# A change to a kernel

A Trainium2 kernel in raw Bass. Each change is traced through the code before it is run; then its result is given, and at the end why.

## The inputs

From the reference program:

~~~python
D_MODEL = 1024
BATCH = 1
SEQ = 512
DEPTH = 4
N_MIXERS = 3
EPS = 1e-6
D_FF = -(-8 * D_MODEL // (3 * 256)) * 256
FOURIER_GROUP = 128
N_FOURIER_GROUPS = D_MODEL // FOURIER_GROUP
S5_GROUP = 16
S5_GROUPS = D_MODEL // S5_GROUP
S5_STATE = 64
S5_DT_MIN = 1e-3
S5_DT_MAX = 1e-1
HEAD_DIM = 64
HEADS_PER_GROUP = D_MODEL // HEAD_DIM
DILATED_GROUPS = ((128, 1), (512, 4), (2048, 16))
N_ATTN_GROUPS = len(DILATED_GROUPS)
N_ATTN_HEADS = N_ATTN_GROUPS * HEADS_PER_GROUP
QKV_WIDTH = N_ATTN_GROUPS * 3 * HEADS_PER_GROUP * HEAD_DIM
ATTN_OUT = HEADS_PER_GROUP * HEAD_DIM
NUM_BUCKETS = 32
MAX_DISTANCE = 1024
N_LAYERS_A = (DEPTH + 2) // 3
N_LAYERS_B = (DEPTH + 1) // 3
N_LAYERS_C = DEPTH // 3
DEPTH_2 = 1
D_MIX = D_MODEL
D_GROUP = D_MIX // 4
N_HEADS = D_GROUP // HEAD_DIM
Q_BLOCK = 128
RWKV_LORA = 32
CONV_WIDTH = 4
LRU_C = 8.0
RMS_EPS = 1e-6
GN_EPS = 64e-5
N_RWKV_SHIFT = 3 * D_GROUP + 2 * RWKV_LORA
N_IN = 14 * D_GROUP + N_HEADS + 2 * RWKV_LORA
def setup_inputs(seed=0):
    out = dict(first_inputs(seed))
    for name, value in second_inputs(seed + 1).items():
        if name != "x":
            out[name + "_2"] = value
    return out
def setup_inputs(seed=0):
    import zlib
    import numpy as np
    out = dict(_drawn_inputs(seed))
    spreads = {}
    factors = {'s5_lambda_re': 64.0,
     'attn_q_gain': 6.541,
     'attn_k_gain': 6.848,
     'b_forget_2': 39.56,
     'rwkv_w2_2': 8.0,
     'rwkv_a0_2': 8.0,
     'rwkv_a2_2': 8.0,
     'rwkv_k_k_2': 8.0,
     'rwkv_k_a_2': 6.366,
     'rwkv_ln_g_2': 7.051,
     'rwkv_ln_b_2': 27.792,
     'lru_conv_b_2': 4.42,
     'lru_b_a_2': 64.0,
     'lru_b_x_2': 64.0}
    for name, (base, spread) in spreads.items():
        noise = np.random.default_rng([zlib.crc32(name.encode()), seed]).standard_normal(out[name].shape)
        drawn = base * np.exp(spread * noise) if base else spread * noise
        out[name] = jnp.asarray(drawn.astype(out[name].dtype))
    for name, factor in factors.items():
        out[name] = (out[name] * factor).astype(out[name].dtype)
    return out
~~~

## The kernel

This version passes the check below. Parts that the changes do not touch are left out, as marked.

~~~python
from contextlib import ExitStack
import numpy as np
import concourse.bass as bass
from concourse import mybir
F32 = mybir.dt.float32
R32 = mybir.dt.float32r
ALU = mybir.AluOpType
ACT = mybir.ActivationFunctionType
AX = mybir.AxisListType.X
RAWS = 2
SLOTS = 3
UT = 16
# ... lines 13 to 66 left out
def act(q, out, a, f, *w, scale=1.0, bias=0.0, accum=None):
# ... lines 68 to 73 left out
    if accum is not None:
        return q.op(lambda e: e.activation(out, a, f, bias=bias, scale=scale, accum_out=accum), *w)
    return q.op(lambda e: e.activation(out, a, f, bias=bias, scale=scale), *w)
# ... lines 77 to 90 left out
    def next(self, hold=False):
        while self.banks[self.n % len(self.banks)].held:
            self.n += 1
        b = self.banks[self.n % len(self.banks)]
        self.n += 1
        b.held = hold
        return b
# ... lines 98 to 123 left out
    def sb(self, ctx, name, shape, dt=F32):
        self.ntmp += 1
        return ctx.enter_context(self.nc.sbuf_tensor(f"{name}_{self.ntmp}", shape, dt))
# ... lines 127 to 185 left out
        self.C, self.at, self.u = C, UT, None
# ... lines 187 to 189 left out
    def next(self):
        if self.at == UT:
            self.u = self.C.unit()
            self.at = 0
        a = self.at
        self.at += 1
        h, l, ready, i = self.u
        return h[:, a * 128:a * 128 + 128], l[:, a * 128:a * 128 + 128], ready, (i if self.at == UT else None)
def gemm(C, T, out, rhs, nk, bg=()):
    tok = None
    for k in range(nk):
        if k in bg:
            C.bg()
        h, l, ready, last = T.next()
# ... lines 204 to 215 left out
        S.tsq = act(C.AC, S.ssq[:, :], S.x[:, 0, :], ACT.Square, tok, S.ssqfree)
# ... lines 217 to 219 left out
        S.tsq = S.sqfree[b] = tt(C.DV, S.ssq[:, :], S.ssq[:, :], S.sq[b][:, :], ALU.add, a, S.tsq)
def rstd(C, S):
    b = C.mb.next()
    p = mmt(C.PE, b.ap, S.ones[:, :], S.ssq[:, :], True, True, S.tsq, b.free)
    S.ssqfree = p
    a = act(C.AC, S.rs[:, :], b.ap, ACT.Ln, p, S.rsfree, scale=1.0 / 1024, bias=S.eps[:, :])
    b.free = a
    return act(C.AC, S.rs[:, :], S.rs[:, :], ACT.Exp, a, scale=-0.5)
def norm_tiles(C, S, g):
    r = rstd(C, S)
    S.ht = []
    for k in range(8):
# ... lines 232 to 237 left out
        S.htffree[i] = d
        S.ht.append([c, d])
        S.rsfree = a
        yield
# ... lines 242 to 244 left out
def add_x(C, S, m, out, p, last=True, nxt=None):
# ... lines 246 to 249 left out
    if nxt is not None:
        gained(C, S, m, nxt, t)
# ... lines 252 to 257 left out
        S.ht = []
    S.ht.append([c, d])
def project(C, S, T, rhs, nxt=None, first=0):
    for m in range(first, 8):
        b = C.gb.next()
        C.PE.wait(b.free)
        p = gemm(C, T, b.ap, rhs, 8)
        add_x(C, S, m, b, p, nxt=nxt)
        C.bg()
    return p
def ffn(C, S, T):
    r = rstd(C, S)
    NH = 11
    with ExitStack() as st:
        ah = C.sb(st, "ah", [128, NH, 512], R32)
        al = C.sb(st, "al", [128, NH, 512], R32)
        sg = [C.sb(st, f"sg{i}", [128, 512]) for i in range(2)]
        af = sg
        afree = [None, None]
        down = None
        for half in range(2):
            at = []
            for j in range(NH):
# ... lines 281 to 284 left out
                pg = gemm(C, T, bg.ap, rhs, 8)
                C.bg()
                C.PE.wait(bu.free)
                pu = gemm(C, T, bu.ap, rhs, 8)
                if half == 1 and j == NH - 1:
                    S.hfree = pu
                bg.free = a = tt(C.DV, sg[i][:, :], bg.ap, S.rs[:, :], ALU.mult, pg, r, afree[i])
                a = act(C.AC, sg[i][:, :], sg[i][:, :], ACT.Silu, a)
                m = tt(C.DV, af[i][:, :], sg[i][:, :], bu.ap, ALU.mult, a, pu)
# ... lines 294 to 300 left out
            for m in range(8):
                b = C.gb.next()
                C.PE.wait(b.free)
                down = gemm(C, T, b.ap, lambda k: (ah[:, k, :], al[:, k, :], at[k]), NH, (5,))
# ... lines 305 to 307 left out
def fourier(C, S, T, g, nxt):
    tiles = norm_tiles(C, S, g)
    with ExitStack() as st:
# ... lines 311 to 372 left out
        S.hfree = hfree
        C.release(cs[3], p)
        C.release(sn[3], p)
        project(C, S, T, lambda k: (mh[:, k, :], ml[:, k, :], yt[k]), nxt)
# ... lines 377 to 388 left out
def s5_prep(C, S, st):
# ... lines 390 to 402 left out
    yield
    if True:
# ... lines 405 to 420 left out
        yield
# ... lines 422 to 427 left out
        yield
        p = p1
        for i in range(2, 9):
# ... lines 431 to 433 left out
            if i % 2:
                yield
        yield
# ... lines 437 to 442 left out
        yield
# ... lines 444 to 450 left out
              cp(D, S.l8[:, 1, 0, :], pw[:, 1, 8, :], p), ts(D, S.l8[:, 1, 1, :], pw[:, 1, 8, :], -1.0, None, ALU.mult, None, p)]
        yield
        for i in range(8):
            w = cmul(C, D, pw[:, 0, i, :], pw[:, 1, i, :], pw[:, 0, i, :], pw[:, 1, i, :], u[5], u[6], u, f, ends, e8)
            f = w
            if i % 2:
                yield
        for i in range(8):
            for hf, s in ((0, 7 - i), (1, i)):
                ends.append(cp(P, G[64 * hf:64 * hf + 64, :, i, :], pw[64 * hf:64 * hf + 64, :, s, :], w))
        S.l8t = e8
        yield
    bl = C.lane(); ol = C.lane(); wl = C.lane(); kl = C.lane()
    bfree = [ends[-1], w]
    cefree = wnfree = [ends[-1], w]
    wtfree = tkfree = None
    tfree = [ends[-1], w]
    for pc in range(16):
        b = bl.dma(C.SP, bc[:, :, :, :], d["s5bc"][pc], bfree)
        done = []
        for (tab, ns, cr, ci, out, fr) in ((E, 10, 2, 3, ce, cefree), (G, 8, 0, 1, wn, wnfree)):
            n = 4 * ns * 16
            v = [t.rearrange("p (g s x) -> p g s x", g=4, s=ns) for t in (t1[:, 0:n], t2[:, 0:n])]
            er, ei = (tab[:, r, :, 4 * pc:4 * pc + 4].rearrange("p s (g x) -> p g s x", x=1)
                      .broadcast_to([128, 4, ns, 16]) for r in range(2))
            xr, xi = (bc[:, r, :, :].rearrange("p g (s x) -> p g s x", s=1).broadcast_to([128, 4, ns, 16])
                      for r in (cr, ci))
            o = [out[:, r, :, :, :] for r in range(2)]
            a = tt(D, v[0], xr, er, ALU.mult, b, tfree, ends[-1])
            c = tt(P, v[1], xi, ei, ALU.mult, b, tfree)
            a = tt(D, o[0], v[0], v[1], ALU.subtract, a, c, fr)
            c = tt(P, v[1], xi, er, ALU.mult, a)
            e = tt(D, v[0], xr, ei, ALU.mult, a)
            if tab is E:
                f = stt(D, out[:, 1, :, :, :].rearrange("p g s x -> p (g s x)"), t1[:, 0:n], -1.0, t2[:, 0:n],
                        ALU.mult, ALU.subtract, e, c)
            else:
                f = tt(D, o[1], v[0], v[1], ALU.add, e, c)
            tfree = [f]
            done.append([a, f])
            yield
        yield
        bfree = f
        ct, wk = done
        un, hf = pc // 2, pc % 2
        dst = d["sO"][un].rearrange("p (g r x) -> p g r x", g=8, r=2)
        for r in range(2):
            o = ol.dma(C.SP, dst[:, 4 * hf:4 * hf + 4, r, :],
                       ce[:, r, :, 1:9, :].rearrange("p g s x -> p g (s x)"), ct)
        ba, bb = C.mb.next(), C.mb.next()
        PE.wait(ba.free, bb.free, ct, wk)
        for g in range(4):
            oa, ob = ba.ap[0:16, 128 * g:128 * g + 128], bb.ap[0:16, 128 * g:128 * g + 128]
            for r in range(2):
                mm(PE, oa, wn[0:64, r, g, 7, :], ce[0:64, r, g, 0:8, :], r == 0, r == 1)
            for r in range(2):
                pm = mmt(PE, ob, wn[64:128, r, g, 0, :], ce[64:128, r, g, 2:10, :], r == 0, r == 1)
        va = ba.ap[0:16, :].rearrange("p (g s x) -> p g s x", g=4, s=8)
        vb = bb.ap[0:16, :].rearrange("p (g s x) -> p g s x", g=4, s=8)
        a = act(A, tk[:, :, 7:15, :], va, ACT.Copy, pm, wtfree)
        c = act(A, tk[:, :, 0:7, :], vb[:, :, 0:7, :], ACT.Copy, pm, wtfree)
        e = tt(D, tk[:, :, 7, :], tk[:, :, 7, :], vb[:, :, 7, :], ALU.add, a, c)
        ba.free, bb.free = a, e
        tkfree = kl.dma(C.SP, d["sK"][:, 960 * pc:960 * pc + 960], wt[0:16, :, :, :].rearrange("p g r x -> p (g r x)")[:, 0:960], e)
        yield
        for r in range(2):
            b4 = C.mb.next()
            PE.wait(b4.free)
            for g in range(4):
                pm = trt(PE, b4.ap[:, 128 * g:128 * g + 128], wn[:, r, g, :, :].rearrange("p s x -> p (s x)"), S.ident)
            b4.free = wc = act(A, wt[:, :, r, :], b4.ap.rearrange("p (g x) -> p g x", g=4), ACT.Copy, pm, tkfree)
        wnfree = pm
        cefree = [pm, o]
        wtfree = wl.dma(C.SP, d["sW"][un][:, 1024 * hf:1024 * hf + 1024], wt[:, :, :, :].rearrange("p g r x -> p (g r x)"), wc)
        yield
    tl = C.lane()
    src = d["sK"].rearrange("q (g x) -> q g x", g=64)
    for t in range(8):
        dst = d["sT"][:, 16 * t:16 * t + 16, :].rearrange("u q (g x) -> q u g x", g=16)
        for un in range(4):
# ... lines 531 to 537 stand in the diff
    C.load(C.used + 1)
    with ExitStack() as st:
        U = C.sb(st, "U", [128, 64, 64])
        H = C.sb(st, "H", [128, 64, 2, 64])
        hf = [C.sb(st, f"hf{i}", [128, 2, 8, 64]) for i in range(2)]
        dsk = C.sb(st, "dsk", [128, 64])
        s1 = C.sb(st, "s1", [128, 2, 2, 64])
        dl = C.lane()
# ... lines 546 to 552 stand in the diff
        ut = []
        z = mset(P, H[:, 0, :, :], 0.0)
        def two(gg):
            return slice(64 * gg, min(64 * gg + 128, 512))
        def pair(t, gg):
            return t[:, gg:min(gg + 2, 8), :].rearrange("p g m -> p (g m)")
        def chunks(un):
            w, _, ready, idx = C.unit()
            wv = w[:, :].rearrange("p (g r x) -> p g r x", g=8, r=2)
            bs = [C.gb.next(), C.gb.next()]
            PE.wait(bs[0].free, bs[1].free, ut[un], ready)
            for gg in range(8):
                for ri in range(2):
                    pm = mmt(PE, bs[ri].ap[:, two(gg)], wv[:, gg, ri, :], pair(U[:, 8 * un:8 * un + 8, :], gg), True, True)
            C.release(idx, pm)
            C.load(idx + 2)
            for ri in range(2):
                pv = bs[ri].ap.rearrange("p (g m) -> p m g", g=8)
                o = H[:, 1:64, ri, 8 * un:8 * un + 8]
                act(A, o[0:64], pv[0:64, 0:63, :], ACT.Copy, pm)
                b = act(A, o[64:128], pv[64:128, 63:0:-1, :], ACT.Copy, pm)
                bs[ri].free = b
            return b
        def same(un):
            w, _, ready, idx = C.unit()
            wv = w[:, :].rearrange("p (g x) -> p g x", g=16)
            for h in range(2):
                b = C.gb.next()
                PE.wait(b.free, ready)
                for gg in range(8):
                    gi = 16 * un + 8 * h
                    pm = mmt(PE, b.ap[:, two(gg)], wv[:, 8 * h + gg, :], pair(U[:, gi:gi + 8, :], gg), True, True)
                uv = U[:, 16 * un + 8 * h:16 * un + 8 * h + 8, :]
                ds = dsk[:, 16 * un + 8 * h:16 * un + 8 * h + 8].rearrange("p (g m) -> p g m", m=1).broadcast_to([128, 8, 64])
                a = tt(P, uv, uv, ds, ALU.mult, pm, dk)
                ytok.append((b, uv, a))
            C.release(idx, pm)
            C.load(idx + 2)
        def same_in():
            b, uv, a = ytok[len(yadd)]
            b.free = tt(D, uv, uv, b.ap.rearrange("p (g m) -> p g m", g=8), ALU.add, a)
            yadd.append(b.free)
        at = [1, 1]
        last = [None, None]
        def step(*halves):
            toks = {}
            for n in halves:
                a0, a1 = 32 * n, 32 * n + 32
                pr = H[:, at[n] - 1:at[n], :, a0:a1].broadcast_to([128, 2, 2, 32])
                toks[n] = tt(D, s1[:, :, :, a0:a1], pr, S.l8[:, :, :, a0:a1], ALU.mult, last[n], S.l8t)
            for n in halves:
                a0, a1 = 32 * n, 32 * n + 32
                toks[n] = tt(D, s1[:, 0, :, a0:a1], s1[:, 0, :, a0:a1], H[:, at[n], :, a0:a1], ALU.add, toks[n])
            for n in halves:
                a0, a1 = 32 * n, 32 * n + 32
                last[n] = tt(D, H[:, at[n], :, a0:a1], s1[:, 0, :, a0:a1], s1[:, 1, ::-1, a0:a1], ALU.add, toks[n])
                at[n] += 1
        hfree = [None, None]
        yl = [C.lane(), C.lane()]
        ylanes = [C.lane() for _ in range(4)]
        yf = [None] * 4
        gf = [None] * 2
        ld = []
        S.ht = []
        def outputs(un):
            i = un % 2
            w, _, ready, idx = C.unit()
            wv = w[:, :].rearrange("p (g r x) -> p g r x", g=8, r=2)
            for ri in range(2):
                for p0, sl in ((0, slice(0, 64)), (64, slice(63, None, -1))):
                    o, s_ = hf[i][p0:p0 + 64, ri, :, :].rearrange("p g m -> p m g"), H[p0:p0 + 64, sl, ri, 8 * un:8 * un + 8]
                    hc = act(A, o, s_, ACT.Copy, last[un // 4], hfree[i])
            b = C.gb.next()
            PE.wait(b.free, ready, hc)
            for gg in range(8):
                for ri in range(2):
                    pm = mmt(PE, b.ap[:, two(gg)], wv[:, gg, ri, :], pair(hf[i][:, ri, :, :], gg), ri == 0, ri == 1)
            hfree[i] = pm
            C.release(idx, pm)
            C.load(idx + 2)
            for _ in range(5):
                if at[1] < 64:
                    step(1)
            uv = U[:, 8 * un:8 * un + 8, :]
            b.free = y = tt(D, uv, uv, b.ap.rearrange("p (g m) -> p g m", g=8), ALU.add, pm, yadd[un])
            ld.append(yl[i].dma(C.SP, d["yx"][un], uv.rearrange("p g m -> p (g m)"), y))
        def back_load(un):
            i = un % 4
            yx = d["yx"][un].rearrange("(t q) (g m) -> g q t m", q=16, m=64)
            for g_ in range(8):
                tok = ylanes[i].dma(C.SP, yb[i][16 * g_:16 * g_ + 16, :].rearrange("p (t m) -> p t m", t=8), yx[g_],
                                    ld[un], yf[i])
            yt.append(tok)
        def back(un):
            i = un % 4
            a = act(A, gb[un % 2][:, :], yb[i][:, :].rearrange("p (t m) -> p m t", t=8), ACT.Gelu_apprx_tanh, yt[un], gf[un % 2])
            yf[i] = a
            c = act(A, S.hh[:, un, :], gb[un % 2][:, :], ACT.Copy, a, S.hfree)
            gf[un % 2] = tt(D, S.hl[:, un, :], gb[un % 2][:, :], S.hh[:, un, :].bitcast(F32), ALU.subtract, c, S.hfree)
            S.ht.append([c, gf[un % 2]])
        ytok, yadd, yt = [], [], []
        for k in range(9):
            if k < 8:
                i = k % 2
                v = lambda t: t.rearrange("p (m t) -> p m t", t=8)
                a = stt(D, S.ht_f[i][:, :].rearrange("p (t m) -> p m t", t=8), v(S.x[:, k, :]),
                        S.gains[:, 8 * g + k:8 * g + k + 1], v(S.rs[:, :]), ALU.mult, ALU.mult, r, fr[i], S.htffree[i])
                fr[i] = lanes[i].dma(C.SP, d["hx"][k], S.ht_f[i][:, :], a)
                sent = fr[i]
            if k:
                hx = d["hx"][k - 1].rearrange("(g q) (t m) -> t q g m", q=16, t=8)
                l = ulanes[(k - 1) % 4]
                for t in range(8):
                    tok = l.dma(C.SP, U[16 * t:16 * t + 16, 8 * k - 8:8 * k, :], hx[t], before)
                ut.append(tok)
            before = sent
            if 2 <= k <= 5:
                last[0] = [z, chunks(k - 2)]
        S.rsfree = a
        S.htffree = list(fr)
        D.serial = 0
        for un in range(4, 8):
            last[1] = [z, chunks(un)]
            for _ in range(5):
                step(0)
        for un in range(4):
            same(un)
            for _ in range(2):
                for _ in range(6):
# ... lines 682 to 687 stand in the diff
                C.stage(C.used)
            if un:
                back_load(un - 1)
            if un > 2:
                back(un - 3)
            D.serial = 2 * (un >= 3)
        back_load(7)
        back(5)
# ... lines 696 to 702 stand in the diff
            rhs = lambda k: (S.hh[:, k, :], S.hl[:, k, :], S.ht[k])
            PE.wait(bv.free)
            pv = gemm(C, T, bv.ap, rhs, 8)
            PE.wait(bg.free)
            pg = gemm(C, T, bg.ap, rhs, 8)
            a = act(A, sg[i][:, :], bg.ap, ACT.Sigmoid, pg, sf[i])
            bg.free = a
            b = tt(D, sg[i][:, :], sg[i][:, :], bv.ap, ALU.mult, a, pv)
            bv.free = b
            sf[i] = tt(D, S.x[:, m, :], S.x[:, m, :], sg[i][:, :], ALU.add, b)
            square_in(C, S, m, sf[i])
        S.hfree = pg
        for m in range(8):
            gained(C, S, m, nxt, None)
        C.fence()
BW = [383, 255, 255]
BO = [0, 383, 638]
BN = 896
def bias_rows(C, S, st):
    d = C.dram
# ... lines 723 to 733 stand in the diff
        p = mmt(C.PE, b.ap[0:16, 0:BW[g]], rb[:, 16 * g:16 * g + 16], oh[:, sl], True, True, t, b.free)
        b.free = v = tt(C.DV, vec[:, sl], b.ap[0:16, 0:BW[g]], mk[:, sl], ALU.add, p)
    l = C.lane()
    for g in range(3):
# ... lines 738 to 743 stand in the diff
    n = (1, 4, 4)[g]
    if n == 1:
        return ap
    return ap.rearrange("p (c i) -> p i c", c=n) if b else ap.rearrange("p (i c) -> p i c", c=n)
def attention(C, S, T, g_, nxt):
    D, A, P, PE = C.DV, C.AC, C.PO, C.PE
    d = C.dram
    norm(C, S, g_)
    with ExitStack() as st:
        mst = C.sb(st, "mst", [128, 3, 4, 16])
        den = C.sb(st, "den", [128, 3, 4, 16])
        nmx = C.sb(st, "nmx", [128, 2, 8])
        gq = C.sb(st, "gq", [128, 6])
        ln = C.lane()
        tg = ln.dma(C.SP, gq[:, :], d["qkg"], C.ft)
        tg = ts(D, gq[:, 0:3], gq[:, 0:3], 0.125, None, ALU.mult, None, tg)
        with ExitStack() as s2:
            V = C.sb(s2, "V", [128, 5, 1024])
            qk = [[C.sb(s2, f"qk{i}{j}", [128, 512]) for j in range(2)] for i in range(2)]
            Pm = [C.sb(s2, f"Pm{i}", [128, 2, 4, 256]) for i in range(2)]
            PT = [C.sb(s2, f"PT{i}", [128, 512]) for i in range(4)]
            rr = S.ht_f
            os_ = [C.sb(s2, f"os{i}", [128, 512]) for i in range(2)]
            bias = C.sb(s2, "bias", [128, 16, 256])
            blane = C.lane()
            olane = [C.lane() for _ in range(2)]
            ofree = [None, None]
            qkfree = [[None, None], [None, None]]
            pmfree = [None, None]
            ptfree = [None] * 4
            rrfree = S.htffree
            nmfree = [None, None]
            vfree = None
            lastbias = C.ft
            od = []
            stages = {}
            btok = {}
            vtok = {}
            npt = [0]
            def load_bias(g):
                w = 256 if g == 0 else 128
                return blane.dma(C.SP, bias[:, :, 0:w], toeplitz(C, g, w), lastbias, S.brow)
            def values(g):
                nonlocal vfree
                if g == 0:
                    spans = [(0, 64), (64, 128), (192, 128), (320, 128), (448, 64)]
                    views = [lambda t, a=a, n=n: t[:, a:a + n] for a, n in spans]
                    rows = [n for _, n in spans]
                else:
                    views = [lambda t, r=r: t.rearrange("p (i c) -> p c i", c=4)[:, r, :] for r in range(4)]
                    rows = [128] * 4
                toks = []
                for cb in range(4):
                    wh, wl, ready, idx = C.unit()
                    for j, (view, n) in enumerate(zip(views, rows)):
                        b = C.gb.next()
                        o = b.ap[0:n, 0:256]
                        PE.wait(b.free, ready)
                        for k in range(8):
                            rh, rl = wh[:, 256 * k:256 * k + 256], wl[:, 256 * k:256 * k + 256]
                            mm(PE, o, view(S.hh[:, k, :]), rh, k == 0, False, S.ht[k])
                            mm(PE, o, view(S.hh[:, k, :]), rl, False, False)
                            p = mmt(PE, o, view(S.hl[:, k, :]), rh, False, k == 7)
                        q = A if j % 2 else D
                        dst = V[0:n, j, 256 * cb:256 * cb + 256]
                        b.free = act(A, dst, o, ACT.Copy, p, vfree) if j % 2 else cp(D, dst, o, p, vfree)
                        toks.append(b.free)
                    C.release(idx, p)
                vtok[g] = [toks[-1], toks[-2]]
            def qkgemm(s):
                g, c = s
                i = c % 2
                bq, bk = C.gb.next(), C.gb.next()
                out = []
                for j, b in enumerate((bq, bk)):
                    PE.wait(b.free)
                    p = gemm(C, T, b.ap, lambda k: (S.hh[:, k, :], S.hl[:, k, :], S.ht[k]), 8)
                    a = act(A, S.sq[j][:, :], b.ap, ACT.Square, p, S.sqfree[j])
                    out.append((b, a, p))
                stages[s] = out
                return p
            def headnorm(s, j):
# ... lines 826 to 833 left out
                a = act(A, rr[j][:, :], n.ap, ACT.Ln, p, rrfree[j], scale=1.0 / 64, bias=S.eps)
# ... lines 835 to 841 left out
            def scores(s):
# ... lines 843 to 850 left out
                for h in range(2):
# ... lines 852 to 854 left out
                    for b0 in range(0, 4, per):
# ... lines 856 to 862 left out
                        if g == 0 and b0 == 0:
                            u = [tt(D, Pm[i][:, h, 0, 64:256], b.ap[:, 64:256], bias[:, hd, 64:256], ALU.add, p, btok[g], pmfree[i]),
                                 tt(D, Pm[i][:, h, 3, 0:192], b.ap[:, 256:448], bias[:, hd, 0:192], ALU.add, p)]
# ... lines 866 to 868 left out
                        else:
                            x0, x1 = bl[0], bl[-1] + 1
                            bb = bias[:, hd:hd + 1, 0:w].broadcast_to([128, len(bl), w])
# ... lines 872 to 879 left out
                    for x in range(4):
                        lo, hi = (64, 256) if g == 0 and x == 0 else (0, 192) if g == 0 and x == 3 else (0, w)
                        e = act(A, Pm[i][:, h, x, lo:hi], Pm[i][:, h, x, lo:hi], ACT.Exp, neg,
                                bias=nmx[:, i, 4 * h + x:4 * h + x + 1], accum=den[:, g, x, hd:hd + 1])
# ... lines 884 to 961 left out
        with ExitStack() as s2:
# ... lines 963 to 1002 left out
            def take_in(k):
                for m in range(4):
                    h, l, ready, last = T.next()
# ... lines 1006 to 1035 left out
            for m in range(4):
                acc[m].held = False
                add_x(C, S, m, acc[m], p, nxt=nxt)
            project(C, S, T, lambda k: (mh[:, k, :], ml[:, k, :], yt[k]), nxt, 4)
# ... lines 1040 to 1042 left out
def mixers(C, S, T, g_):
# ... lines 1044 to 1047 left out
    with ExitStack() as st:
# ... lines 1049 to 1088 left out
        def proj():
            b = C.gb.next(True)
            PE.wait(b.free)
            p = gemm(C, T, b.ap, hrhs, 8, (4,))
# ... lines 1093 to 1101 left out
        z_ = act(A, cum[64:68, :], lo[64:68, 1:513], ACT.Identity, a, tld, bias=pr[64:68, BF:BF + 1])
# ... lines 1103 to 1107 left out
        e = act(A, f, f, ACT.Ln, e, bias=1.0)
# ... lines 1109 to 1112 left out
        def rwkv(pp, rk_v):
# ... lines 1114 to 1127 left out
            yield
            b = take(C.mb.next())
            p = pmm(b, 0, b.ap, w2a[0:32, 128 * pp:128 * pp + 128], lo[0:32, 1:513], True, True, tlo)
            y0 = act(A, a_[:, :], b.ap, ACT.Sigmoid, p, wait0, bias=p1(W0 + pp))
# ... lines 1132 to 1134 left out
            ta = act(A, b_[:, :], b.ap, ACT.Sigmoid, p, bias=p1(A0 + pp))
# ... lines 1136 to 1148 left out
            yield
# ... lines 1150 to 1165 left out
            yield
            outs = []
            for l, r, o, mi in ((be, ka, LT, 7), (kp, ka, MT, 7), (be, rh, NB, 6), (kp, rh, NK, 6)):
# ... lines 1169 to 1178 left out
                yield
# ... lines 1180 to 1188 left out
            yield
# ... lines 1190 to 1203 left out
            for n in range(1, 6):
# ... lines 1205 to 1207 left out
                yield
# ... lines 1209 to 1214 left out
                yield
# ... lines 1216 to 1218 left out
            yield
# ... lines 1220 to 1227 left out
            yield
            s_ = mset(D, ST[0][:, :], 0.0, wait0)
            Y = take(C.gb.next(True))
            for c in range(8):
# ... lines 1232 to 1242 left out
                yield
# ... lines 1244 to 1255 left out
                yield
# ... lines 1257 to 1263 left out
            yield
            b = take(C.mb.next())
            p = pmm(b, 0, b.ap, S.bones, XT[:, :], True, True, q)
            b.free = q = act(A, XT[:, :], b.ap, ACT.Ln, p, scale=1.0 / 64, bias=epg)
# ... lines 1268 to 1271 left out
            yield
# ... lines 1273 to 1284 left out
        x1 = act(A, rp[:, 0:2], rp[:, 0:2], ACT.Ln, x1, bias=1.0)
        x2 = ts(D, rp[:, 2:4], pr[:, LM:LM + 2], 0.0, 8.0, ALU.min, ALU.mult, tld)
        x2 = stt(D, rp[:, 4:6], rp[:, 0:2], -8.0, rp[:, 2:4], ALU.mult, ALU.add, x1, x2)
        def lru(got, ends):
            lfree = None
            for n in range(2):
# ... lines 1291 to 1301 left out
                yield
                gt = []
                for w, dst, bias in ((n, rg, BA), (2 + n, ig, BX)):
                    b = take(C.mb.next())
                    p = pmm(b, 0, b.ap, lw[:, w, :], xc, True, True, y, tlw)
                    b.free = x = act(A, dst, b.ap, ACT.Sigmoid, p, lfree, bias=p1(bias + n))
# ... lines 1308 to 1312 left out
                yield
# ... lines 1314 to 1317 left out
                yield
# ... lines 1319 to 1322 left out
                yield
# ... lines 1324 to 1334 left out
        while lgen in C.bgs:
# ... lines 1336 to 1338 left out
        S.ssqfree = S.rsfree = gated(7, S.x2[1][:, :], lfree)
# ... lines 1340 to 1351 left out
        def attend(kind, between=None):
# ... lines 1353 to 1365 left out
            for pp in range(2):
# ... lines 1367 to 1374 left out
                def score(h, x):
# ... lines 1376 to 1385 left out
                    if kind == 0:
# ... lines 1387 to 1394 left out
                        yield
                        y = act(A, w[:, 0:n], w[:, 0:n], ACT.Exp, m, bias=rp[:, c0:c0 + 1], accum=rp[:, c1:c1 + 1])
# ... lines 1397 to 1399 left out
                    else:
# ... lines 1401 to 1403 left out
                        y = act(A, e1, e1, ACT.Ln, y, bias=1.0)
                        b.held = True
                        yield
# ... lines 1407 to 1415 left out
                    yield h, x, i, y
# ... lines 1417 to 1452 left out
                if between and pp == 0:
                    between()
            state["v"] = p
        def between():
# ... lines 1457 to 1459 left out
            T.skip(second[2][1])
            C.bgs.append(rwkv(1, second))
            C.bg()
        attend(0, between)
# ... lines 1464 to 1471 left out
        S.ht = yt
        S.htffree = [(PE.sem, PE.n)] * 2
        S.sqfree = [(D.sem, D.n)] * 2
        project(C, S, T, hrhs)
# ... lines 1476 to 1521 left out
def _s5(I):
# ... lines 1523 to 1528 left out
    ds = I["s5_d"][0].reshape(64, 16).T
# ... lines 1530 to 1540 left out
def _bias_consts():
# ... lines 1542 to 1549 left out
    mk = np.zeros((16, 896), np.float32)
    o = 0
    for n, mid, dil, step in ((383, 191, 1, 1), (255, 127, 4, 1), (255, 127, 4, 4)):
# ... lines 1553 to 1556 left out
        mk[:, o:o + n] = np.where(ok, 0, -1e30)
# ... lines 1558 to 1562 left out
    return oh, mk, sel
def _w_in(w):
# ... lines 1565 to 1567 left out
    fq, fk, fv, fg, ff, sq, sk, sv, sg, rw, rg, lx, lg = (w[:, a:b] for a, b in zip(o, o[1:]))
# ... lines 1569 to 1575 left out
    return np.concatenate([_units(_tiles(np.concatenate([low, rkv(0), lx], 1))), _units(_tiles(np.concatenate([fg, sg, rg, lg], 1))),
                           v(fv), qk(fq, fk)[0:1], _units(_tiles(rkv(1))), qk(fq, fk)[1:2], v(sv), qk(sq, sk)])
def _params(I):
    p = np.zeros((128, 40), np.float32)
    def put(c, a, n):
        p[:, c:c + n] = a.reshape(n, 128).T
# ... lines 1582 to 1593 left out
    c = np.zeros((128, 15, 64), np.float32)
    s, t = np.meshgrid(np.arange(64), np.arange(64), indexing="ij")
    for n in range(6):
        m = 1 << n
        c[:, n] = np.concatenate([((s // (2 * m) == t // (2 * m)) & (s % (2 * m) < m) & (t % (2 * m) >= m))] * 2)
    c[:, 6] = np.concatenate([s <= t] * 2)
    c[:, 7] = np.concatenate([s < t] * 2)
    c[:, 8] = np.concatenate([s == t] * 2)
    q, k = np.meshgrid(np.arange(128), np.arange(128), indexing="ij")
    c[:, 9:11] = np.where(k > q, -1e30, 0).reshape(128, 2, 64)
    c[:, 11:13] = np.where(k >= q, -1e30, 0).reshape(128, 2, 64)
    c[:, 13:15] = (k < q).reshape(128, 2, 64)
    return c
WEIGHTS = (("dft", 2), ("f0", 4), ("ffn0", 33), ("glu", 8), ("ffn1", 33), ("qkv", 36), ("wo", 4), ("ffn2", 33),
           ("f3", 4), ("ffn3", 33), ("win", 15), ("wout2", 4))
class State:
    pass
def two_model_stack(nc, d):
    off, n = {}, 0
    for name, k in WEIGHTS:
        off[name] = n
        n += k
    for nm, shape in (("sW", [8, 128, 2048]), ("sT", [4, 128, 2048]), ("sO", [8, 128, 2048]), ("sK", [16, 64 * 240]),
                      ("hx", [8, 128, 512]), ("yx", [8, 128, 512]), ("sB", [16, 128 * BN]), ("sA", [24, 128, 512])):
        d[nm] = nc.dram_tensor(nm, shape, F32).ap()
    ctx = ExitStack()
    with ctx:
        C = Core(nc, ctx, d)
        S = State()
        S.x = C.sb(ctx, "x", [128, 8, 512])
        S.hh = C.sb(ctx, "hh", [128, 8, 512], R32)
        S.hl = C.sb(ctx, "hl", [128, 8, 512], R32)
        S.ssq = C.sb(ctx, "ssq", [128, 512])
        S.rs = C.sb(ctx, "rs", [128, 512])
        S.sq = [C.sb(ctx, f"sq{i}", [128, 512]) for i in range(2)]
        S.ht_f = [C.sb(ctx, f"htf{i}", [128, 512]) for i in range(2)]
        S.gains = C.sb(ctx, "gains", [128, 80])
        S.cst = C.sb(ctx, "cst", [128, 384])
        S.cdh = C.sb(ctx, "cdh", [128, 256], R32)
        S.cdl = C.sb(ctx, "cdl", [128, 256], R32)
        S.l8 = C.sb(ctx, "l8", [128, 2, 2, 64])
        ep = C.sb(ctx, "eps", [128, 2])
        S.eps, S.epg = ep[:, 0:1], ep[:, 1:2]
        S.ident, S.ones, S.bones = S.cst[:, 0:128], S.cst[:, 128:256], S.cst[:, 256:384]
        S.ssqfree = S.rsfree = S.hfree = None
        S.sqfree, S.htffree = [None, None], [None, None]
        S.x2 = [S.ssq, S.rs]
        def add(*names):
            for i in range(off[names[0]], off[names[-1]] + dict(WEIGHTS)[names[-1]]):
                C.units.append((d["w"][i], True, None))
        T = Tiles(C)
        cl = C.lane()
        tx = [C.lane().dma(C.SP, S.x[:, m, :], d["xT"][m]) for m in range(8)]
        cd = S.ht_f[0][:, 0:256]
        cl.dma(C.SP, S.cst[:, :], d["cst"])
        cl.dma(C.SP, S.gains[:, :], d["gains"])
        tc = cl.dma(C.SP, cd, d["cd"])
        add("dft", "ffn0")
        C.load(1)
        for m in range(8):
            square_in(C, S, m, tx[m])
        for q in (C.PE, C.AC, C.DV, C.PO):
            q.wait(tc)
        te = mset(C.PO, S.eps, 1e-6)
        a = act(C.AC, S.cdh[:, :], cd, ACT.Copy, te)
        S.cdt = tt(C.DV, S.cdl[:, :], cd, S.cdh[:, :].bitcast(F32), ALU.subtract, a)
        S.htffree = [S.cdt, None]
        C.stage(1)
        pst = ExitStack()
        C.bgs.append(s5_prep(C, S, pst))
        C.bg()
        fourier(C, S, T, 0, 4)
        ffn(C, S, T)
        while C.bgs:
            C.bg()
        C.fence(S.prep)
        pst.close()
        for nm, k in (("sW", 8), ("sT", 4), ("sO", 8)):
            for i in range(k):
                C.units.append((d[nm][i], False, S.prep))
# ... lines 1674 to 1682 stand in the diff
        ffn(C, S, T)
        fourier(C, S, T, 3, 7)
        ffn(C, S, T)
        mixers(C, S, T, 8)
        C.SP.wait(last_norm(C, S, 9))
        block = ctx.enter_context(nc.Block())
        @block.sync
        def _(e):
            C.SP.play(e)
        @block.scalar
        def _(e):
            C.AC.play(e)
        @block.vector
        def _(e):
            C.DV.play(e)
        @block.gpsimd
        def _(e):
            C.PO.play(e)
        @block.tensor
        def _(e):
            C.PE.play(e)
def _cst():
    c = np.zeros((128, 384), np.float32)
    c[:, 0:128] = np.eye(128)
    c[:, 128:256] = 1
    c[:64, 256:320] = 1
    c[64:, 320:384] = 1
    return c
def _arrays(I):
    dft, cd = _dft()
    oh, mk, sel = _bias_consts()
    w = np.concatenate([
        dft, _units(_tiles(I["fnet_w_out"][0])), _ffn(I["ffn_w_gate_up"][0], I["ffn_w_down"][0]), _glu(I["s5_w_glu"][0]),
        _ffn(I["ffn_w_gate_up"][1], I["ffn_w_down"][1]), _qkv(I["attn_w_qkv"][0]), _units(_turned(_tiles(I["attn_w_o"][0]))),
        _ffn(I["ffn_w_gate_up"][2], I["ffn_w_down"][2]), _units(_tiles(I["fnet_w_out"][1])),
        _ffn(I["ffn_w_gate_up"][3], I["ffn_w_down"][3]), _w_in(I["w_in_2"][0]), _units(_tiles(I["w_out_2"][0]))])
    g = np.concatenate([I["norm_mix_g"], I["norm_ffn_g"], I["norm_g_2"], I["final_g_2"][None]])
    qk = np.concatenate([I["attn_q_gain"][0], I["attn_k_gain"][0]]).T
    a = {"w": w, "cst": _cst(), "gains": g.reshape(10, 8, 128).transpose(2, 0, 1).reshape(128, 80), "cd": cd,
         "xT": I["x"][0].T.reshape(8, 128, 512), "onehot": oh, "bmask": mk, "sel": np.concatenate([sel, np.zeros((112, 8, 128), np.float32)]), "relb": I["rel_bias"],
         "qkg": np.concatenate([qk, qk]), "c2": _c2(), "params": _params(I),
         "w2a": np.concatenate([I["rwkv_w2_2"][0], I["rwkv_a2_2"][0]]), "lwa": I["lru_w_a_2"][0], "lwx": I["lru_w_x_2"][0]}
    a.update(_s5(I))
    return {k: np.ascontiguousarray(v) for k, v in a.items()}
def kernel(**inputs):
    import concourse.bacc as _bacc
    from concourse.bass_utils import run_bass_kernel_spmd as _run
    arrays = _arrays({k: np.asarray(v) for k, v in inputs.items()})
    nc = _bacc.Bacc("TRN2", target_bir_lowering=False, num_devices=1)
    d = {k: nc.dram_tensor(f"in_{k}", v.shape, mybir.dt.from_np(v.dtype), kind="ExternalInput").ap()
         for k, v in arrays.items()}
    d["out"] = nc.dram_tensor("out_0", (8, 128, 512), F32, kind="ExternalOutput").ap()
    two_model_stack(nc, d)
    r = _run(nc, [{f"in_{k}": v for k, v in arrays.items()}], core_ids=[0])
    return np.ascontiguousarray(r.results[0]["out_0"].reshape(1024, 512).T).reshape(1, 512, 1024)
~~~

## The check

Each version is built for the chip and then run in the instruction-level simulator with its race detector on. The run must end, and the outputs must be finite and agree with the reference within bounds. A version can fail by a data race, a semaphore race, a deadlock, NaN or inf, wrong values, a read of memory that it has not written, or a refusal by the build. The simulator fills memory that was never written with NaN and refuses most reads of bytes that still belong to an earlier tile. The race detector takes semaphore waits and drains, with what follows from them, as order. Queue order serves between TensorE's matmuls and transposes, except in the row-tile case below; on another engine it does not order a compute instruction's write after an earlier compute instruction's read, whatever the distance. It also counts as data races, when nothing orders them, two engines on one PSUM bank and 32-partition quadrant, reads included; two matmuls from different row tiles of one tiling mode into one bank and quadrant; and two Pool instructions in which different Q7 cores both read or both write the same 16 partitions, the cores being counted from each operand's start partition. A wait on an engine's compute instruction covers its earlier compute instructions. Most reads of SBUF or PSUM bytes last written under another tensor's name are refused, padding included.

## Change 1, to the kernel above

~~~diff
--- before.py
+++ after.py
@@ -531,7 +531,7 @@
             tok = tl.dma(C.SP, dst[:, un, :, :], src[:, 16 * un:16 * un + 16, (7 - t) * 16:(7 - t) * 16 + 128], tkfree)
     S.prep = [cefree, wtfree, tok]
     yield
-def s5(C, S, T, g, nxt):
+def s5(C, S, T, g, nxt, between):
     D, A, P, PE = C.DV, C.AC, C.PO, C.PE
     d = C.dram
     r = rstd(C, S)
@@ -546,7 +546,6 @@
         dk = dl.dma(C.SP, dsk[:, :], d["s5d"], C.ft)
         yb = [C.sb(st, f"yb{i}", [128, 512]) for i in range(4)]
         gb = [C.sb(st, f"gb{i}", [128, 512]) for i in range(2)]
-        sg = [C.sb(st, f"sgl{i}", [128, 512]) for i in range(2)]
         fr = [None, None]
         lanes = [C.lane(), C.lane()]
         ulanes = [C.lane() for _ in range(4)]
@@ -682,6 +681,7 @@
                     if at[0] < 64:
                         step(0, 1)
                 same_in()
+        next(between)
         for un in range(8):
             outputs(un)
             if un == 7:
@@ -696,7 +696,7 @@
         back(6)
         C.stage(C.used + 1)
         back(7)
-        sf = [None, None]
+        sg, sf = yb, [yf[0], yf[1]]
         for m in range(8):
             i = m % 2
             bv, bg = C.gb.next(), C.gb.next()
@@ -723,11 +723,12 @@
     oh = C.sb(st, "oh", [32, BN])
     rb = C.sb(st, "rb", [32, 48])
     mk = C.sb(st, "mk", [16, BN])
-    vec = C.sb(st, "vec", [16, BN])
+    vec = mk
     l = C.lane()
     l.dma(C.SP, oh[:, :], d["onehot"], C.ft)
     l.dma(C.SP, rb[:, :], d["relb"], C.ft)
     t = l.dma(C.SP, mk[:, :], d["bmask"], C.ft)
+    yield
     for g in range(3):
         b = C.mb.next()
         sl = slice(BO[g], BO[g] + BW[g])
@@ -738,6 +739,7 @@
         n = BW[g]
         row = vec[:, BO[g]:BO[g] + n].rearrange("h (r x) -> h r x", r=1).broadcast_to([16, 128, n])
         S.brow = l.dma(C.SP, d["sB"][:, 128 * BO[g]:128 * (BO[g] + n)].rearrange("h (r x) -> h r x", r=128), row, v)
+    yield
 def toeplitz(C, g, w):
     return bass.AP(C.dram["sB"].tensor, 128 * BO[g] + 127, [[BW[g] - 1, 128], [128 * BN, 16], [1, w]])
 def natural(g, ap, b):
@@ -1674,9 +1676,10 @@
         add("glu", "ffn2")
         add("dft")
         add("f3", "wout2")
-        s5(C, S, T, 1, 5)
         with ExitStack() as st:
-            bias_rows(C, S, st)
+            bias = bias_rows(C, S, st)
+            next(bias)
+            s5(C, S, T, 1, 5, bias)
             ffn(C, S, T)
             C.fence(S.brow)
         attention(C, S, T, 2, 6)
~~~

### Trace

1. The diff, hunk by hunk.
 - `s5` gains a parameter `between`.
 - The two `sgl` buffers, `[128, 512]` each, are no longer allocated.
 - `next(between)` stands after the four `same(un)` trips and before the first `outputs(un)`.
 - `sg, sf = yb, [yf[0], yf[1]]` puts the gate scratch into `yb[0]` and `yb[1]`.
 - `bias_rows`: `vec = mk`, a yield after the three loads, and a yield at the end.
 - Main: `bias_rows` is created and advanced once before `s5`. The stack `st` now surrounds `s5` and `ffn`.

2. Generator control. The first `next(bias)` runs through the allocations of `oh`, `rb` and `mk` and through three DMAs, then stops at the first yield. `next(between)` in `s5` resumes there, runs g = 0, 1, 2 and stops at the final yield, so no StopIteration reaches the caller. `s5` has no local named `next`; its parameter is `nxt`, and the methods called `next` belong to other objects. `S.brow` is set before `C.fence(S.brow)` and before attention's `load_bias` needs it. The main program's name `bias` is not used for anything else in the printed lines.

3. Space. `st` now lives across `s5`, so a sum is due, in bytes per partition.
 - Persistent: `x`, `hh`, `hl` 49152; `ssq`, `rs` 4096; `sq` 4096; `ht_f` 4096; `gains` 320; `cst` 1536; `cdh`, `cdl` 2048; `l8` 1024; `eps` 8. Total 66376.
 - Weights: a unit has UT * 128 = 2048 columns, 8192 bytes. If the buffers follow the names, RAWS = 2 gives 16384 and SLOTS = 3 with h and l gives 49152. Running total 131912.
 - `s5`: `U` 16384, `H` 32768, `hf` 8192, `dsk` 256, `s1` 1024, `yb` 8192, `gb` 4096. Total 70912, running 202824.
 - Bias: `oh` 3584, `rb` 192, `mk` 3584. Total 7360, running 210184.

 The Trainium skill's SBUF page gives 224 KiB less a 16 KiB scratch, 212992 bytes, so 2808 remain. The constructor lines of `Core` are left out, so a further small buffer there cannot be ruled out. With `sgl` kept, the sum would be 214280 and over. The two removals are what bring it under, and no printed line exceeds the limit.

4. Early loads. Do the DMAs into `oh`, `rb`, `mk` hit bytes still used by the prep buffers? Before them stand `C.fence(S.prep)` and then `pst.close()`. `S.prep = [cefree, wtfree, tok]` covers the last `sO` and `sW` stores and the `sT` copies, and those copies wait on `tkfree`, the last `sK` store. The bias loads wait on `C.ft`, just as the `dsk` load in `s5` does. `s5` then allocates above these tensors, so its buffers do not overlap them. Its exit closes only its own stack, and `ffn` also allocates above `st`.

5. In-place mask. `v = tt(C.DV, vec[:, sl], b.ap[0:16, 0:BW[g]], mk[:, sl], ALU.add, p)` now reads and writes the same bytes at the same positions. Slices by g: 0:383, 383:638, 638:893. They are disjoint, so g = 1 never reads a sum made at g = 0, and g = 2 reads only loaded mask values. One input comes from PSUM and one from SBUF, both starting at partition 0, which is legal for VectorE. Does the load of `mk` come before the read? The matmul waits `t`, the last token of a lane on which all three loads count, and the add waits `p`, so the order follows. The row DMA waits `v` and reads just its slice, and no later trip writes that slice. The name is `mk` throughout, with no stale bytes of another tensor.

6. Does the missing automatic order on VectorE matter? `D.serial = 0` is in force at the new site. The lines that define it are left out, but if it removes waits between Vector instructions, the three adds need none. They touch disjoint slices, the PSUM bank is handed over by `p` and `b.free = v`, and neighbouring Vector work touches `H`, `s1`, `S.l8`, `U` and the `gb` banks. `last[n]` and `yadd` are explicit tokens, so three interposed instructions break no chain between steps.

7. PSUM at the new site. The bias matmuls take `C.mb` banks. In `s5`, `mb` is used only by `rstd`, whose reader is recorded in `b.free`; prep's readers were fenced. The matmul waits `b.free`. `chunks`, `same` and `outputs` take `C.gb` banks, a separate object, and reuse of an `mb` bank waits on the Vector add.

8. Could SP block for ever? SP reaches the three `sB` stores after the `C.load(idx + 2)` calls of the `same` trips, and waits `v`. That add needs earlier Vector work, whose inputs come from `same(0..3)` and `chunks`, and the loads that those need are DMAs queued before. PE's bias matmuls need `t` and bank frees. Nothing they need sits behind the stores on SP; the `yx` stores and `outputs` loads come later and feed only later work. No cycle.

9. `yb` as gate scratch. `back(un)` uses `yb[un % 4]`. Trips un = 3..7 of the outputs loop call `back(0)` to `back(4)`, and `back(5)`, `back(6)`, `back(7)` follow. The last user of `yb[0]` is `back(4)`, which sets `yf[0]`; that of `yb[1]` is `back(5)`, which sets `yf[1]`. The last loads into these two are `back_load(4)` and `back_load(5)`; `back_load(7)` goes to `yb[3]`. The list is built after `back(7)`, so it holds the final tokens.
 At m = 0 the Sigmoid writes `yb[0]` after waiting `pg` and `sf[0] = yf[0]`, the Gelu that read it. That Gelu had waited `yt[4]`, so the DMA write is ordered too. m = 1 does the same with `yf[1]`. At m = 2, and likewise at m = 7 on `yb[1]`, `sf[i]` is the Vector add of two trips before. Each read of the scratch follows its own full Sigmoid write, under the name `yb`. The closing `C.fence()` comes after them.

10. Completion of the `sB` stores. `C.fence()` at the end of `s5` does not name `S.brow`, so the stores may be in flight during `ffn`. Their source `mk` stays allocated until `C.fence(S.brow)`, and `S.brow` is the full count of the lane's three stores. How `C.lane()` hands out semaphores is left out; `s5` takes 13 lanes after the first bias lane, and the store lane is taken only before `ffn`, which opens none in its printed lines. Attention's lanes come after the fence on `S.brow`. The semaphore of the stores is therefore at its final value before the next visible lane request.

11. Weighing. The access with most risk is the Sigmoid write into `yb[0]` and `yb[1]`, closed by `sf = [yf[0], yf[1]]` taken after `back(7)`. The in-place mask is closed by the disjoint `sl` and the wait on `p`. What remains is the space margin of 2808 bytes against unseen buffers and the hidden lane allocator, neither shown to fail. The forecast is that the version passes.

Verdict before the run: it passes the check (chance of passing: 86 in 100).

### Result

The version passed the check.

## Why change 1 passed

A near version was refused by the build:

~~~text
AssertionError: ran out of SBUF while allocating tensor gb1_60 (dt.float32[128, 512]); need 2048B, have 1088B (base=228256, top=229344)
  line 1739, in kernel: two_model_stack(nc, d)
  line 1683, in two_model_stack: s5(C, S, T, 1, 5, bias)
  line 548, in s5: gb = [C.sb(st, f"gb{i}", [128, 512]) for i in range(2)]
  line 126, in sb: return ctx.enter_context(self.nc.sbuf_tensor(f"{name}_{self.ntmp}", shape, dt))
~~~

From that version to this one:

~~~diff
--- before.py
+++ after.py
@@ -547,5 +547,4 @@
         yb = [C.sb(st, f"yb{i}", [128, 512]) for i in range(4)]
         gb = [C.sb(st, f"gb{i}", [128, 512]) for i in range(2)]
-        sg = [C.sb(st, f"sgl{i}", [128, 512]) for i in range(2)]
         fr = [None, None]
         lanes = [C.lane(), C.lane()]
@@ -698,5 +697,5 @@
         C.stage(C.used + 1)
         back(7)
-        sf = [None, None]
+        sg, sf = yb, [yf[0], yf[1]]
         for m in range(8):
             i = m % 2
@@ -725,5 +724,5 @@
     rb = C.sb(st, "rb", [32, 48])
     mk = C.sb(st, "mk", [16, BN])
-    vec = C.sb(st, "vec", [16, BN])
+    vec = mk
     l = C.lane()
     l.dma(C.SP, oh[:, :], d["onehot"], C.ft)
~~~

The tight place is SBUF. `st` now surrounds `s5`, so `oh`, `rb` and `mk` lie under all of its buffers. The near version kept `vec` at 3584 bytes and `sgl` at 4096. Its message at `gb1_60` reads need 2048, have 1088, base 228256, top 229344: 960 short.

`vec = mk` lowers that base by 3584 to 224672. After `gb1` it is 226720, which leaves 2624. Keeping `sgl` would then overrun by 1472 (arithmetic, not run), so both removals are needed.

Neither reuse costs correctness. In `bias_rows` the add writes only `vec[:, sl]`. The slices 0:383, 383:638 and 638:893 are disjoint, so each trip reads a loaded mask. The matmul waits `t` and the add waits `p`.

In `s5`, `sg, sf = yb, [yf[0], yf[1]]` is built after `back(7)`. `yf[0]` is then the Gelu of `back(4)` and `yf[1]` that of `back(5)`, the last readers of those buffers. The Sigmoid waits `sf[i]`, and the later loads go to `yb[2]` and `yb[3]`.

The capacity rule comes from the message. The code supplies the rest.

On a chip. No chip run of this version is shown, and a pass in the simulator leaves that open.

The trace in hindsight. The forecast was right. Step 3 decided it, with steps 5 and 9 closing the two reuses. One false number in step 3: "so 2808 remain". The message gives 229344 - 226720 = 2624 after `gb1`. Of the 184 bytes between, 32 are the top lying below 224 KiB (229376). The other 152 are bytes that the sum lacked, in unprinted buffers or padding, if the 16 KiB scratch lies below the base. Its conclusion that the two removals bring the sum under the limit holds. Step 3 also guessed the weight buffers from `RAWS` and `SLOTS`, and the base bears that out to within those 152 bytes. Steps 6 and 10 left `D.serial` and the lane allocator unseen. The pass shows no fault from either in the simulator, without showing their lines.

To carry over. When a stack of temporaries is widened to surround another phase, add the live SBUF bytes at the allocation where that phase holds the most (its last one, if it frees nothing on the way, as in `s5`). For each buffer then reused to make room, unless it is rewritten in place by its last reader, find that reader's token and check that the first new write is ordered after it.
